# A change to a kernel

A Trainium2 kernel in raw Bass. Each change is traced through the code before it is run; then its result is given, and at the end why.

## The inputs

From the reference program:

~~~python
D_MODEL = 1024
BATCH = 1
SEQ = 1024
DEPTH = 2
DEC_BATCH = 8
DEC_SEQ = 1
PAST_LEN = 4096
PAGE_SIZE = 128
N_AB = (DEPTH + 1) // 2
N_C = DEPTH // 2
SB_HEADS = 8
SB_HEAD_DIM = 64
SB_WIDTH = SB_HEADS * SB_HEAD_DIM
SB_BLOCK = 128
SB_LOGIT_BIAS_INIT = -8.0
GDN_HEADS = 4
GDN_DK = 128
GDN_DV = 128
GDN_WIDTH = GDN_HEADS * GDN_DV
GDN_CONV_DIM = GDN_HEADS * (2 * GDN_DK + GDN_DV)
CONV_W = 4
GDN_CHUNK = 64
AB_SIZES = (SB_WIDTH, SB_WIDTH, SB_WIDTH, SB_WIDTH, GDN_CONV_DIM, GDN_WIDTH, GDN_HEADS, GDN_HEADS)
AB_IN = 4 * SB_WIDTH + GDN_CONV_DIM + GDN_WIDTH + 2 * GDN_HEADS
AB_OUT = SB_WIDTH + GDN_WIDTH
RET_HEADS = 4
RET_DK = D_MODEL // RET_HEADS
RET_DV = 2 * D_MODEL // RET_HEADS
RET_WIDTH = RET_HEADS * RET_DV
RET_CHUNK = 128
ROPE_BASE = 10000.0
C_SIZES = (RET_HEADS * RET_DK, RET_HEADS * RET_DK, RET_WIDTH, RET_WIDTH)
C_IN = 2 * RET_HEADS * RET_DK + 2 * RET_WIDTH
MEM_LEN = 256
XA_HEADS = 4
XA_HEAD_DIM = D_MODEL // XA_HEADS
NORM_EPS = 1e-6
~~~

The reference program's inputs, by name, type and shape:

~~~text
x_prompt: float32 [1, 1024, 1024]
x_sample: float32 [8, 1, 1024]
mem_prompt: float32 [1, 256, 1024]
cache_sb_k: float32 [1, 320, 128, 8, 64]
cache_sb_v: float32 [1, 320, 128, 8, 64]
state_gdn: float32 [1, 8, 4, 128, 128]
state_gdn_conv: float32 [1, 8, 3, 1536]
state_ret: float32 [1, 8, 4, 256, 512]
cache_mem_k: float32 [2, 8, 256, 4, 256]
cache_mem_v: float32 [2, 8, 256, 4, 256]
page_table: int32 [8, 32]
norm_mix_g: float32 [2, 1024]
norm_xa_g: float32 [2, 1024]
w_in_ab: float32 [1, 1024, 4104]
sb_logit_bias: float32 [1, 8]
conv_w_gdn: float32 [1, 4, 1536]
gdn_a_log: float32 [1, 4]
gdn_dt_bias: float32 [1, 4]
gdn_norm_g: float32 [1, 128]
w_out_ab: float32 [1, 1024, 1024]
w_in_c: float32 [1, 1024, 6144]
ret_norm_g: float32 [1, 512]
w_out_c: float32 [1, 2048, 1024]
xa_wq: float32 [2, 1024, 1024]
xa_wk: float32 [2, 1024, 1024]
xa_wv: float32 [2, 1024, 1024]
xa_wo: float32 [2, 1024, 1024]
norm_final_g: float32 [1024]
~~~

## The kernel

This version passes the check below. Parts that the changes do not touch are left out, as marked.

~~~python
import concourse.bass as bass
import numpy as np
from concourse import mybir
from contextlib import ExitStack
D = 1024
T = 1024
S = 8
NT = T + S
MEM = 256
PAST_PAGES = 32
PAGE = 128
N_PHYS = 320
SBH, SBD = 8, 64
GH = 4
XH, XD = 4, 256
RH = 4
KT = D // 128
NCH = 3
CH = NT // NCH
CHUNK = 128
# ... lines 21 to 23 left out
GDN_SCALE = 128 ** -0.5
AB_Q, AB_K, AB_GATES, AB_V, AB_QKV = 0, 4, 8, 9, 13
AB_Z = 25
AB_GZ = 29
AB_TILES = 33
C_Q, C_K, C_V, C_PLAIN, C_Z, C_TILES = 0, 8, 16, 32, 32, 48
# ... lines 30 to 36 stand in the diff
CONST_W = _at
def constants():
    c = np.zeros((128, CONST_W), np.float32)
    p = np.arange(128)[:, None]
    f = np.arange(128)[None, :]
    def put(name, value):
        a, b = CONST[name]
        c[:value.shape[0], a:b] = value
# ... lines 45 to 47 left out
    put("neg_tri", -(p >= f).astype(np.float32))
    put("tri", (p <= f).astype(np.float32))
    put("strict_up", (p < f).astype(np.float32))
    lv = []
    for n in range(7):
        b = 1 << n
        lv.append(((p // (2 * b) == f // (2 * b)) & (p // b % 2 == 1) & (f // b % 2 == 0)).astype(np.float32))
# ... lines 55 to 62 stand in the diff
def rope_tables():
    inv = np.float32(10000.0) ** (-np.arange(128, dtype=np.float32) / np.float32(128))
    pos = np.concatenate([np.arange(T), np.full(S, PAST_PAGES * PAGE)]).astype(np.float32)
    ang = inv.astype(np.float32)[:, None] * pos[None, :]
    return np.stack([np.cos(ang), np.sin(ang)], axis=1).astype(np.float32)
RETC_W = 128 + 128 + 3
def retention_tables():
# ... lines 70 to 72 left out
    scale = np.float32(XD ** -0.5)
# ... lines 74 to 81 left out
class Kit:
    used = ()
    def semaphore(self, name):
        s = self.nc.alloc_semaphore(name)
        self.used = (*self.used, s)
        return s
    def recycle(self, most=100):
# ... lines 89 to 101 left out
def loop(eng, n, body):
    body(0, True)
    if n > 1:
        with eng.Fori(1, n) as i:
            body(i, False)
def dram_tile(ap, t):
    return ap[bass.ds(t, 1)].rearrange("o p n -> (o p) n")
def linear(k, w, w0, n_tiles, hi, lo, tokens, n_chunks, func=None, out=None, out0=0, resid=None):
# ... lines 110 to 112 left out
    with ExitStack() as ctx:
        def sb(name, shape, dt=f32):
            return ctx.enter_context(nc.sbuf_tensor(k.name(name), shape, dt))
        def sem(name):
            return [k.semaphore(k.name(f"{name}{u}")) for u in range(2)]
# ... lines 118 to 121 left out
        loaded, hi_done, lo_done = sem("w_loaded"), sem("w_hi_done"), sem("w_lo_done")
        mm_done, evac_done, stored = sem("mm_done"), sem("evac_done"), sem("stored")
        ps = k.ps
        def acc(u):
            return ps[:, 3 * u:3 * u + n_chunks, 0:ch]
        block = ctx.enter_context(nc.Block())
        @block.sync
        def _(sp):
            def store(i, u):
                sp.wait_ge(evac_done[u], i + 1)
                sp.dma_start(dram_tile(out, out0 + 2 * i + u), stage[:, u, :]).then_inc(stored[u], 16)
# ... lines 133 to 163 left out
                def body(i, first, us):
                    for u in us:
                        hi_of(i, first, (u,))
                        split_lo(dve, i, u, first)
# ... lines 168 to 180 left out
            def _(act):
                seq(act, n_tiles, split_hi(act, act.copy))
            @block.gpsimd
            def _(pool):
                def body(i, first, us):
                    for u in us:
                        split_lo(pool, i, u, first)
                seq(pool, n_tiles, body)
# ... lines 189 to 217 left out
        def sb(name, shape):
            return ctx.enter_context(nc.sbuf_tensor(k.name(name), shape, f32))
        def sem(name):
            return k.semaphore(k.name(name))
# ... lines 222 to 225 left out
        y_done, hi_done, lo_done, stored = sem("y_done"), sem("hi_done"), sem("lo_done"), [sem("st0"), sem("st1")]
        x, ps, ones = k.x, k.ps, k.c("ones")
        block = ctx.enter_context(nc.Block())
# ... lines 229 to 279 left out
def load_split(k, src, src0, hi, lo, tokens):
# ... lines 281 to 283 left out
    with ExitStack() as ctx:
        y = ctx.enter_context(nc.sbuf_tensor(k.name("in_raw"), [128, SLOTS, tokens], f32))
        loaded = [k.semaphore(k.name(f"loaded{u}")) for u in range(SLOTS)]
        hi_done = k.semaphore(k.name("hi_done"))
        lo_done = k.semaphore(k.name("lo_done"))
        block = ctx.enter_context(nc.Block())
        @block.sync
        def _(sp):
            for kt in range(KT):
                if kt >= SLOTS:
                    sp.wait_ge(lo_done, kt - SLOTS + 1)
                sp.dma_start(y[:, kt % SLOTS, :], src[src0 + kt]).then_inc(loaded[kt % SLOTS], 16)
        @block.scalar
        def _(act):
            for kt in range(KT):
                act.wait_ge(loaded[kt % SLOTS], 16 * (kt // SLOTS + 1))
                act.copy(hi[:, kt, :], y[:, kt % SLOTS, :]).then_inc(hi_done, 1)
# ... lines 301 to 309 left out
    nc, ALU, AF, f32, f32r, ps = k.nc, k.ALU, k.AF, k.f32, k.f32r, k.ps
# ... lines 311 to 321 left out
        _, c, i = SB_STEPS[t % NS]
# ... lines 323 to 326 left out
        def sb(name, shape, dt=f32):
            return ctx.enter_context(nc.sbuf_tensor(k.name(name), shape, dt))
        def sem(name):
            return k.semaphore(k.name(name))
# ... lines 331 to 334 left out
        vt, gate, gated = sb("v_t", [128, T]), sb("gate", [128, T]), sb("gated", [128, T])
# ... lines 336 to 346 left out
        bias_in, v_in, gate_in, tables_done, vt_done, vnext_done, vtok_done = (
            sem(x) for x in ("bias_in", "v_in", "gate_in", "tables", "vt_done", "vnext", "vtok_done"))
        z_done, zc_done, e_done, l_done, sp_done, hi_done, lo_done = (
            sem(x) for x in ("z", "zc", "e", "l", "sp", "sp_hi", "sp_lo"))
        acc_done, sum_done, a_done, av_done, og_done, stored, zeroed = (
            sem(x) for x in ("acc", "sum", "a", "av", "og", "stored", "zeroed"))
        block = ctx.enter_context(nc.Block())
# ... lines 354 to 365 left out
            def store(p):
                sp.dma_start(dram_tile(og, p)[:, 0:T], gated[:, :]).then_inc(stored, 16)
# ... lines 368 to 502 left out
            def values(p):
                dve.wait_ge(vnext_done, 2 * p + 2)
                dve.wait_ge(av_done, NS * p)
                dve.tensor_copy(vtok[:, :, :], vnext[:, :, :]).then_inc(vtok_done, 1)
# ... lines 507 to 542 left out
            def values(p, half, bank, dst):
                act.wait_ge(vt_done, 2 * p + half + 1)
                act.copy(dst[:, 4 * half:4 * half + 4].rearrange("p t n -> p (t n)"), ps[:, bank, :]).then_inc(vnext_done, 1)
# ... lines 546 to 619 left out
    nc, ALU, AF, f32, f32r, ps = k.nc, k.ALU, k.AF, k.f32, k.f32r, k.ps
# ... lines 621 to 627 left out
        def sb(name, shape, dt=f32):
            return ctx.enter_context(nc.sbuf_tensor(k.name(name), shape, dt))
        def sem(name):
            return k.semaphore(k.name(name))
# ... lines 632 to 635 left out
        pt = sb("page_table", [1, S * NP], mybir.dt.int32)
        qs, gate = sb("qs", [128, 4, S]), sb("gate", [128, 4, S])
# ... lines 638 to 640 left out
        prod = sb("prod", [128, G * 512])
# ... lines 642 to 644 left out
        om = sb("masked", [128, 512])
        osT, gated = sb("osT", [128, 4, S]), sb("gated", [128, 4, S])
        loaded = [sem(f"w_loaded{n}") for n in range(NPOS)]
        hi_done, lo_done, mm_done, evac_done = sem("w_hi"), sem("w_lo"), sem("mm"), sem("evac")
        stored = [sem(f"w_stored{n}") for n in range(5)]
# ... lines 650 to 653 left out
        k_in, v_in = [sem("k_in0"), sem("k_in1")], [sem("v_in0"), sem("v_in1")]
        block = ctx.enter_context(nc.Block())
# ... lines 656 to 766 left out
                dve.tensor_tensor(om[:, :], ps[:, OB, :], k.c("sb_diag"), ALU.mult).then_inc(om_done, 1)
# ... lines 768 to 911 left out
        def sb(name, shape):
            return ctx.enter_context(nc.sbuf_tensor(k.name(name), shape, f32))
        def sem(name):
            return [k.semaphore(k.name(f"{name}{u}")) for u in range(2)]
# ... lines 916 to 922 left out
        loaded, chain, y_done, act_done, tail_done, stored = (
            sem(n) for n in ("loaded", "chain", "y", "silu", "tail", "stored"))
        zeroed = k.semaphore(k.name("zeroed"))
        block = ctx.enter_context(nc.Block())
# ... lines 927 to 954 left out
        def _(pool):
            pool.memset(x[:, :, 0:3], 0.0).then_inc(zeroed, 1)
# ... lines 957 to 992 left out
    nc, ALU, AF, f32, ps = k.nc, k.ALU, k.AF, k.f32, k.ps
    N = GH
    with ExitStack() as ctx:
        def sb(name, shape):
            return ctx.enter_context(nc.sbuf_tensor(k.name(name), shape, f32))
        def sem(name):
            return [k.semaphore(k.name(f"{name}{u}")) for u in range(2)]
        x, sq, r, y = (sb(n, [128, 2, NT]) for n in ("l2_x", "l2_sq", "l2_r", "l2_y"))
        loaded, sq_done, ss_done, log_done, r_done, y_done, stored = (
            sem(n) for n in ("loaded", "sq", "ss", "log", "r", "y", "stored"))
        block = ctx.enter_context(nc.Block())
# ... lines 1004 to 1058 left out
    nc, ALU, AF, f32, ps = k.nc, k.ALU, k.AF, k.f32, k.ps
# ... lines 1060 to 1062 left out
        def sb(name, shape):
            return ctx.enter_context(nc.sbuf_tensor(k.name(name), shape, f32))
# ... lines 1065 to 1075 left out
    nc, ALU, AF, f32, ps = k.nc, k.ALU, k.AF, k.f32, k.ps
    NG, NTT = NCK * GH, NCK + 1
    with ExitStack() as ctx:
        def sb(name, shape):
            return ctx.enter_context(nc.sbuf_tensor(k.name(name), shape, f32))
        def sem(name):
            return k.semaphore(k.name(name))
# ... lines 1083 to 1092 left out
            sem(n) for n in ("loaded", "zeroed", "transposed", "gt", "x", "clip", "e", "u", "ru", "rest", "rest2",
                             "ln", "log1p", "sp", "al", "g", "sums", "row", "row_copied", "c0", "c1", "c2", "c3",
                             "c1b", "beta", "eg", "sel", "sel_sum", "gs"))
        block = ctx.enter_context(nc.Block())
        rows = lambda v: v[:, None, :].broadcast_to((128, NTT, GH))
        flat = lambda v: v[:, 0:NCK, :].rearrange("p t h -> p (t h)")
        @block.sync
        def _(sp):
            sp.dma_start(raw[:, :], ab[AB_GATES][0:8, :]).then_inc(loaded, 16)
            sp.dma_start(al[:, :], a_log.broadcast_to((128, GH))).then_inc(loaded, 16)
            sp.dma_start(db[:, :], dt_bias.broadcast_to((128, GH))).then_inc(loaded, 16)
        @block.gpsimd
        def _(pool):
            pool.memset(gt[:, NCK, :], 0.0).then_inc(zeroed, 1)
# ... lines 1107 to 1190 left out
    nc, ALU, AF, f32, ps = k.nc, k.ALU, k.AF, k.f32, k.ps
# ... lines 1192 to 1194 left out
        def sb(name, shape):
            return ctx.enter_context(nc.sbuf_tensor(k.name(name), shape, f32))
        def sem(name):
            return k.semaphore(k.name(name))
        q, kk, v = (sb(n, [128, GH, 2 * CHUNK]) for n in ("gq", "gk", "gv"))
        col = sb("gcol", [128, 4, NP])
# ... lines 1201 to 1204 left out
        loaded, col_done, diff_done, clip_done, exp_done, dec_done = (
            sem(n) for n in ("loaded", "col", "diff", "clip", "exp", "dec"))
        kk_done, qk_done, a0_done, attn_done = sem("kk"), sem("qk"), sem("a0d"), sem("attn")
        bm_done, p1_done, m1_done, p2_done, p3_done, t_done, tt_done = (
            sem(n) for n in ("bm", "p1", "m1d", "p2", "p3", "td", "ttd"))
        kt_done, vt_done, kbe_done, kd_done, vb_done, w_done, u_done, wc_done, uc_done, er_done, qe_done = (
            sem(n) for n in ("kt", "vt", "kbed", "kd", "vbd", "w", "u", "wc", "uc", "er", "qe"))
# ... lines 1212 to 1226 left out
        block = ctx.enter_context(nc.Block())
# ... lines 1228 to 1274 left out
                            dve.tensor_tensor(t_[:, :, :], mask(k.c("ident")), m1[:, :, :], ALU.subtract).then_inc(t_done, 1)
# ... lines 1276 to 1281 left out
                        dve.tensor_tensor(tt[:, :, :], mask(k.c("ident")), banks(2), ALU.subtract).then_inc(tt_done, 1)
# ... lines 1283 to 1349 left out
def gdn_states(k, conv, og, gains, ab, cols, gs, state_in, state_p, state_s, w_all, u_all, attn_all, qe_all, kd_all):
    k.recycle()
    nc, ALU, AF, f32, ps = k.nc, k.ALU, k.AF, k.f32, k.ps
    NS = GH * S
    with ExitStack() as outer:
        o_all = outer.enter_context(nc.sbuf_tensor(k.name("gdn_o"), [128, GH, NT], f32))
        with ExitStack() as ctx:
            def sb(name, shape):
                return ctx.enter_context(nc.sbuf_tensor(k.name(name), shape, f32))
            def sem(name):
                return k.semaphore(k.name(name))
# ... lines 1361 to 1415 left out
            def _(sp):
                sp.wait_ge(s_done, NCK + 1)
                sp.dma_start(state_p, s[:, NCK % 2]).then_inc(stored, 16)
                sp.wait_ge(stored, 16)
        with ExitStack() as ctx:
            def sb(name, shape):
                return ctx.enter_context(nc.sbuf_tensor(k.name(name), shape, f32))
            def sem(name):
                return k.semaphore(k.name(name))
# ... lines 1425 to 1428 left out
                sem(n) for n in ("loaded", "ks", "dec", "m", "d", "vn", "rows", "st", "o", "oc", "stored"))
# ... lines 1430 to 1478 left out
            def _(act):
                act.wait_ge(o_done, 1)
                act.copy(o_all[:, :, T:NT], ps[:, 1, 0:NS].rearrange("p (h s) -> p h s", h=GH)).then_inc(oc_done, 1)
        head_norms(k, o_all, GH, 1, gains, G_GDN, ab, AB_GZ, og, GH)
def head_norms(k, o, groups, subs, gains, g_col, gate, gate0, og, og0):
    k.recycle()
    nc, ALU, AF, f32, ps = k.nc, k.ALU, k.AF, k.f32, k.ps
    N = groups * subs
    with ExitStack() as ctx:
        def sb(name, shape):
            return ctx.enter_context(nc.sbuf_tensor(k.name(name), shape, f32))
        def sem(name):
            return k.semaphore(k.name(name))
# ... lines 1492 to 1494 left out
        loaded, stored = [sem("ld0"), sem("ld1")], [sem("st0"), sem("st1")]
        block = ctx.enter_context(nc.Block())
        @block.sync
        def _(sp):
            def store(t):
                sp.wait_ge(y_done, t + 1)
                sp.dma_start(og[og0 + t], y[:, t % 2, :]).then_inc(stored[t % 2], 16)
# ... lines 1502 to 1512 left out
        def _(act):
# ... lines 1514 to 1520 left out
            for g in range(groups):
# ... lines 1522 to 1526 left out
                act.activation(r[:, g % 2, :].rearrange("p (c n) -> p c n", c=NCH), ps[:, 3 * (g % 2):3 * (g % 2) + 3, 0:CH],
                               AF.Ln, bias=k.c("eps"), scale=1.0 / (128 * subs)).then_inc(log_done, 1)
                act.wait_ge(log_done, g + 1)
                act.activation(r[:, g % 2, :], r[:, g % 2, :], AF.Exp, scale=-0.5).then_inc(r_done, 1)
# ... lines 1531 to 1542 left out
        def _(dve):
            for t in range(N):
# ... lines 1545 to 1547 left out
                if t >= 2:
                    dve.wait_ge(stored[t % 2], 16 * (t // 2))
                gc = g_col + j
                dve.scalar_tensor_tensor(y[:, t % 2, :], o[:, t, :], gains[:, gc:gc + 1], r[:, g % 2, :], ALU.mult,
                                         ALU.mult).then_inc(n_done, 1)
# ... lines 1553 to 1803 stand in the diff
        def sb(name, shape):
            return ctx.enter_context(nc.sbuf_tensor(k.name(name), shape, f32))
        cs = sb("rope", [128, 2, NT])
        qk = [(sb("ret_q", [128, 2, NT]), sb("ret_k", [128, 2, NT])) for _ in range(2)]
        x, t = sb("rot_x", [128, 2, 2, NT]), sb("rot_t", [128, 2, NT])
# ... lines 1809 to 1812 left out
def rotate(eng, ALU, cs, x, t, dst, waits, parts, done):
    n = 0
    for j in range(2):
        eng.wait_ge(waits[j], 16)
        for half, (a, b, op) in enumerate(((0, 1, ALU.subtract), (1, 0, ALU.add))):
# ... lines 1818 to 1823 left out
            eng.tensor_tensor(dst[j][:, half, :], t[:, 0], t[:, 1], op).then_inc(done, 1)
def rotary(k, cc, rope, cs, x, t, q, kk):
    k.recycle()
    nc = k.nc
    with ExitStack() as ctx:
        table = k.semaphore(k.name("table"))
        loaded = [k.semaphore(k.name(f"loaded{j}")) for j in range(2)]
        parts, done = k.semaphore(k.name("products")), k.semaphore(k.name("rotated"))
        block = ctx.enter_context(nc.Block())
        @block.sync
        def _(sp):
            sp.dma_start(cs[:, :, :], rope).then_inc(table, 16)
            for j, t0 in enumerate((C_Q, C_K)):
                sp.dma_start(x[:, j], cc[t0:t0 + 2].rearrange("t p n -> p t n")).then_inc(loaded[j], 16)
        @block.vector
        def _(dve):
            dve.wait_ge(table, 16)
            rotate(dve, k.ALU, cs, x, t, (q, kk), loaded, parts, done)
def retention_head(k, cc, h, ret_const, q, kk, og, gains, state_in, state_p, state_s, rotation):
    k.recycle()
    nc, ALU, AF, f32, ps = k.nc, k.ALU, k.AF, k.f32, k.ps
    NSL = 4
    NV = 4
    DV = 4
    assert NCK == S
    with ExitStack() as ctx:
        def sb(name, shape):
            return ctx.enter_context(nc.sbuf_tensor(k.name(name), shape, f32))
        def sem(name):
            return k.semaphore(k.name(name))
        rc = sb("ret_c", [128, RETC_W])
        vt = sb("ret_vt", [128, NV, DV, 128])
# ... lines 1856 to 1867 left out
        v_in = [sem(f"v_in{u}") for u in range(NV)]
        out_stored, new_stored = ([sem(f"{n}{u}") for u in range(2)] for n in ("out_st", "new_st"))
        old_in = [sem(f"old{j}") for j in range(NSL)]
        i_done, in_done, kt_done, kz_done, vt_done, v_done, qx_done, o_done, ds_done, s_done = (
            sem(n) for n in ("i", "inner", "kt", "kz", "vt", "v", "qx", "o", "ds", "s"))
        sq_done, ss_done, log_done, r_done, y_done, out_done = (sem(n) for n in ("sq", "ss", "log", "r", "y", "out"))
        ks_done, rows_done, scaled, new_done, so_done = (sem(n) for n in ("ks", "rows", "scaled", "new", "so"))
# ... lines 1875 to 1882 left out
        block = ctx.enter_context(nc.Block())
        @block.sync
        def _(sp):
            def values(c):
# ... lines 1887 to 2063 left out
        def _(act):
# ... lines 2065 to 2074 left out
            def scale(n):
# ... lines 2076 to 2085 left out
            def inverse_root(c):
# ... lines 2087 to 2090 left out
                act.activation(rr, ps[:, 1, SS:SS + width(c)], AF.Ln, bias=k.c("eps"),
                               scale=1.0 / (128 * DV)).then_inc(log_done, 1)
# ... lines 2093 to 2109 left out
            def _(pool):
                cs, x, t, *qk = rotation
                rotate(pool, ALU, cs, x, t, qk, x_in, parts, rotated)
# ... lines 2113 to 2123 left out
def trunk_program(nc, ins, outs, upto=99):
    k = Kit()
    k.nc, k.ALU, k.AF, k.AX = nc, mybir.AluOpType, mybir.ActivationFunctionType, mybir.AxisListType
# ... lines 2127 to 2129 left out
    def name(x):
        count[0] += 1
        return f"{x}_{count[0]}"
    k.name = name
    with ExitStack() as ctx:
        def scratch(n, shape):
            return nc.dram_tensor(n, shape, f32, kind="Internal").ap()
        ab = scratch("ab", (AB_TILES, 128, NT))
        cc = scratch("cc", (C_TILES, 128, NT))
        og = scratch("og", (16, 128, NT))
        xq = scratch("xq", (KT, 128, NT))
        conv = scratch("conv", (12, 128, NT))
        k.ps = ctx.enter_context(nc.psum_tensor("ps", [128, 8, 512], f32))
# ... lines 2143 to 2147 left out
        def load_residual(x, *more):
            with ExitStack() as stack:
                got = k.semaphore(name("residual_loaded"))
                block = stack.enter_context(nc.Block())
                @block.sync
                def _(sp):
                    for dst, src in ((x[:, :, :], ins["x_t"].rearrange("t p n -> p t n")), *more):
                        sp.dma_start(dst, src).then_inc(got, 16)
                    sp.wait_ge(got, 16 * (1 + len(more)))
# ... lines 2157 to 2162 left out
        with a as hi, b as lo, c as m_hi, d as m_lo:
            with nc.sbuf_tensor("layer0_in", [128, KT, NT], f32) as x:
# ... lines 2165 to 2188 left out
        def project_out(w, w0, tile0):
            a, b = halves(NT)
            with a as hi, b as lo:
                load_split(k, og, tile0, hi, lo, NT)
                linear(k, w, w0, KT, hi, lo, NT, NCH, resid=x)
        def cross_attention(layer):
            a, b = halves(NT)
# ... lines 2196 to 2203 stand in the diff
        if upto < 6:
            return
        a, b = halves(NT)
        with a as hi, b as lo:
            norm(k, gains, G_MIX + KT, hi, lo)
            linear(k, ins["w_c"], 0, C_PLAIN, hi, lo, NT, NCH, func=AF.Copy, out=cc)
# ... lines 2210 to 2217 left out
def copy_out(k, pairs):
    nc = k.nc
    with ExitStack() as ctx:
        done = ctx.enter_context(nc.semaphore(k.name("copied")))
        block = ctx.enter_context(nc.Block())
        @block.sync
        def _(sp):
            for dst, src in pairs:
                sp.dma_start(dst, src).then_inc(done, 16)
            sp.wait_ge(done, 16 * len(pairs))
def weight_tiles(w):
    kk, f = w.shape
# ... lines 2230 to 2239 left out
def kernel(**inputs):
# ... lines 2241 to 2244 left out
    ins = {n: nc.dram_tensor(f"in_{n}", arrays[n].shape, mybir.dt.from_np(arrays[n].dtype), kind="ExternalInput").ap()
           for n in INPUTS}
    outs = {n: nc.dram_tensor(f"out_{n}", shape, mybir.dt.float32, kind="ExternalOutput").ap()
# ... lines 2248 to 2252 left out
def layout(inputs):
# ... lines 2254 to 2256 left out
    q, kk, v, z, qkv, gz, ga, gb = (w[:, cuts[j]:cuts[j + 1]] for j in range(8))
# ... lines 2258 to 2289 left out
def unpack(got):
    y = from_tiles(got["y_t"])
    kv, vv = from_tiles(got["sb_k_t"]), from_tiles(got["sb_v_t"])
    mem = [from_tiles(got["mem_kv_t"][8 * j:8 * j + 8]) for j in range(4)]
# ... lines 2294 to 2303 left out
~~~

## The check

Each version is built for the chip and then run in the instruction-level simulator with its race detector on. The run must end, and the outputs must be finite and agree with the reference within bounds. A version can fail by a data race, a semaphore race, a deadlock, NaN or inf, wrong values, a read of memory that it has not written, or a refusal by the build. The simulator fills memory that was never written with NaN and refuses most reads of bytes that still belong to an earlier tile. The race detector takes semaphore waits and drains, with what follows from them, as order. Queue order serves between TensorE's matmuls and transposes, except in the row-tile case below; on another engine it does not order a compute instruction's write after an earlier compute instruction's read, whatever the distance. It also counts as data races, when nothing orders them, two engines on one PSUM bank and 32-partition quadrant, reads included; two matmuls from different row tiles of one tiling mode into one bank and quadrant; and two Pool instructions in which different Q7 cores both read or both write the same 16 partitions, the cores being counted from each operand's start partition. A wait on an engine's compute instruction covers its earlier compute instructions. Most reads of SBUF or PSUM bytes last written under another tensor's name are refused, padding included.

## Change 1, to the kernel above

~~~diff
--- before.py
+++ after.py
@@ -30,7 +30,7 @@
 CONST = {}
 _at = 0
 for _name, _n in (("ident", 128), ("ones", 128), ("neg_ones", 128), ("neg_tri", 128), ("tri", 128),
-                  ("strict_up", 128), ("levels", 7 * 128), ("sb_diag", 512), ("xa_diag", 1024), ("eps", 1),
+                  ("strict_up", 128), ("levels", 7 * 128), ("sb_diag", 512), ("xs_diag", 512), ("xs_pick", S), ("eps", 1),
                   ("gq_scale", 2)):
     CONST[_name] = (_at, _at + _n)
     _at += _n
@@ -55,8 +55,8 @@
     put("levels", np.concatenate(lv, axis=1))
     on = (p // 32 == p % 32 // 8) & (np.arange(512)[None, :] // 64 == p % 8)
     put("sb_diag", on.astype(np.float32))
-    h = np.arange(4)[:, None]
-    put("xa_diag", (np.arange(1024)[None, :] // 256 == h).astype(np.float32))
+    put("xs_diag", (p < 64) * (p // 32 * 2 + np.arange(512)[None, :] // 256 == p % 4).astype(np.float32))
+    put("xs_pick", ((p < 64) & (p % 32 // XH == np.arange(S)[None, :])).astype(np.float32))
     put("eps", np.full((128, 1), EPS, np.float32))
     put("gq_scale", np.broadcast_to(np.array([128 ** -0.5, 1.0], np.float32), (128, 2)))
     return c
@@ -1553,251 +1553,305 @@
                 dve.wait_ge(n_done, t + 1)
                 dve.wait_ge(loaded[t % 2], 16 * (t // 2 + 1))
                 dve.tensor_tensor(y[:, t % 2, :], y[:, t % 2, :], z[:, t % 2, :], ALU.mult).then_inc(y_done, 1)
-def xa_prompt(k, xq, kv, kv0, og):
+def cross_attend(k, xq, kv, kv0, mem_k, mem_v, s0, og):
     k.recycle()
     nc, ALU, AF, f32, ps = k.nc, k.ALU, k.AF, k.f32, k.ps
-    NB = T // 128
+    NB = 4
+    BT = NB * 128
+    PER = T // BT
+    NBATCH = XH * PER
     MB = MEM // 128
+    NR = S * XH
+    NKV = 4
+    SCALE = XD ** -0.5
+    HALF = D // 2
+    MID = NBATCH // 2
+    PV_SLOTS = [(MID, 2)] + [(n, j) for n in range(MID + 1, NBATCH) for j in range(3)]
+    assert len(PV_SLOTS) > S and 2 * MID == S
     with ExitStack() as ctx:
         def sb(name, shape):
             return ctx.enter_context(nc.sbuf_tensor(k.name(name), shape, f32))
         def sem(name):
             return k.semaphore(k.name(name))
-        q = sb("xa_q", [128, 2, T])
-        kk, vt = sb("xa_k", [128, 2, MEM]), sb("xa_vt", [128, 2, MEM])
+        q = sb("xa_q", [128, 2, 2, T])
+        kk, vt = sb("xa_k", [128, 2, 2, MEM]), sb("xa_vt", [128, 2, 2, MEM])
         v = sb("xa_v", [128, MB, XD])
-        p = sb("xa_p", [128, NB, MEM])
-        pt = sb("xa_pt", [128, MB, T])
-        mx, nmx, sm, rs = (sb(n, [128, NB]) for n in ("xa_mx", "xa_nmx", "xa_sum", "xa_rs"))
-        o = sb("xa_o", [128, 2, T])
-        (loaded, vt_done, v_done, s_done, mx_done, nmx_done, e_done, rs_done, p_done, t_done, pt_done, o_done,
-         oc_done, stored) = (sem(n) for n in ("loaded", "vt", "v", "s", "mx", "nmx", "e", "rs", "p", "t", "pt", "o",
-                                              "oc", "stored"))
+        p = sb("xa_p", [128, 2, NB, MEM])
+        pt = sb("xa_pt", [128, MB, BT])
+        mx, nmx, sm, rs = (sb(n, [128, 2, NB]) for n in ("xa_mx", "xa_nmx", "xa_sum", "xa_rs"))
+        o = sb("xa_o", [128, 2, 2, BT])
+        head_in, stored = ([sem(f"{n}{u}") for u in range(2)] for n in ("head_in", "stored"))
+        (vt_done, v_done, s_done, mx_done, nmx_done, e_done, rs_done, p_done, t_done, pt_done, o_done, oc_done) = (
+            sem(n) for n in ("vt", "v", "s", "mx", "nmx", "e", "rs", "p", "t", "pt", "o", "oc"))
+        qs = sb("xs_q", [128, KT, S])
+        cached = sb("xs_kv", [128, NKV, MB, D])
+        prod = sb("xs_prod", [128, MB, D])
+        z = sb("xs_z", [128, MB, NR])
+        zt = sb("xs_zt", [NR, MEM])
+        smx, snmx, ssm, srs = (sb(n, [NR, 1]) for n in ("xs_mx", "xs_nmx", "xs_sum", "xs_rs"))
+        spt = sb("xs_pt", [128, MB, NR])
+        om = sb("xs_masked", [2 * NR, HALF])
+        so = sb("xs_o", [128, KT, S])
+        cached_in = [sem(f"cached{j}") for j in range(NKV)]
+        (q_in, rows_done, dot_done, zt_done, smx_done, snmx_done, se_done, srs_done, sp_done, st_done, spt_done,
+         pv_done, om_done, col_done, so_done, so_stored) = (
+            sem(n) for n in ("q_in", "rows", "dot", "zt", "smx", "snmx", "se", "srs", "sp", "st", "spt", "pv", "om",
+                             "col", "so", "so_st"))
         block = ctx.enter_context(nc.Block())
         @block.sync
         def _(sp):
-            def body(h, first):
-                if not first:
-                    sp.wait_ge(oc_done, 4 * h)
+            def head(h):
+                u = h % 2
+                if h >= 2:
+                    sp.wait_ge(s_done, PER * (h - 1))
+                    sp.wait_ge(vt_done, h - 1)
+                for dst, src in ((q, xq[2 * h:2 * h + 2, :, 0:T]), (kk, kv[kv0 + 2 * h:kv0 + 2 * h + 2]),
+                                 (vt, kv[kv0 + 8 + 2 * h:kv0 + 8 + 2 * h + 2])):
+                    sp.dma_start(dst[:, u], src.rearrange("t p n -> p t n")).then_inc(head_in[u], 16)
+            def cache(i):
+                if i >= S + NKV:
+                    sp.wait_ge(pv_done, i - S - NKV + 1)
+                elif i >= NKV:
+                    sp.wait_ge(dot_done, i - NKV + 1)
+                src = mem_k[s0 + i] if i < S else mem_v[s0 + i - S]
+                sp.dma_start(cached[:, i % NKV], src.rearrange("(b p) n -> p b n", p=128)).then_inc(cached_in[i % NKV], 16)
+            def store(n):
+                sp.wait_ge(oc_done, n + 1)
+                sp.dma_start(og[2 * (n // PER):2 * (n // PER) + 2, :, BT * (n % PER):BT * (n % PER) + BT]
+                             .rearrange("t p n -> p t n"), o[:, n % 2]).then_inc(stored[n % 2], 16)
+            head(0)
+            sp.dma_start(qs[:, :, :], xq[:, :, T:NT].rearrange("t p n -> p t n")).then_inc(q_in, 16)
+            cache(0)
+            cache(1)
+            head(1)
+            cache(2)
+            cache(3)
+            for n in range(NBATCH):
+                if n >= 1:
+                    store(n - 1)
+                if n % PER == 0 and 2 <= n // PER + 1 < XH:
+                    head(n // PER + 1)
                 for j in range(2):
-                    sp.dma_start(q[:, j, :], dram_tile(xq, 2 * h + j)[:, 0:T]).then_inc(loaded, 16)
-                    sp.dma_start(kk[:, j, :], dram_tile(kv, kv0 + 2 * h + j)).then_inc(loaded, 16)
-                    sp.dma_start(vt[:, j, :], dram_tile(kv, kv0 + 8 + 2 * h + j)).then_inc(loaded, 16)
-                sp.wait_ge(oc_done, 4 * h + 4)
-                for j in range(2):
-                    sp.dma_start(dram_tile(og, 2 * h + j)[:, 0:T], o[:, j, :]).then_inc(stored, 16)
-            loop(sp, XH, body)
-            sp.wait_ge(stored, 32 * XH)
+                    if NKV + 2 * n + j < 2 * S:
+                        cache(NKV + 2 * n + j)
+            store(NBATCH - 1)
+            sp.wait_ge(so_done, S)
+            sp.dma_start(og[0:KT, :, T:NT].rearrange("t p n -> p t n"), so[:, :, :]).then_inc(so_stored, 16)
+            sp.wait_ge(so_stored, 16)
+            for u in range(2):
+                sp.wait_ge(stored[u], 16 * (NBATCH // 2))
         @block.tensor
         def _(pe):
-            def body(h, first):
-                pe.wait_ge(loaded, 96 * (h + 1))
+            def scores(n):
+                h = n // PER
+                if n % PER == 0:
+                    pe.wait_ge(head_in[h % 2], 48 * (h // 2 + 1))
+                if n >= 1:
+                    pe.wait_ge(e_done, NB * n)
+                for b in range(NB):
+                    a = BT * (n % PER) + 128 * b
+                    for j in range(2):
+                        last = pe.matmul(ps[:, b // 2, MEM * (b % 2):MEM * (b % 2) + MEM], q[:, h % 2, j, a:a + 128],
+                                         kk[:, h % 2, j, :], start=(j == 0), stop=(j == 1))
+                last.then_inc(s_done, 1)
+            def values(h):
+                if h >= 1:
+                    pe.wait_ge(oc_done, PER * h)
                 for m in range(MB):
                     for j in range(2):
                         last = pe.transpose(ps[:, 4, (2 * m + j) * 128:(2 * m + j) * 128 + 128],
-                                            vt[:, j, 128 * m:128 * m + 128], k.c("ident"))
+                                            vt[:, h % 2, j, 128 * m:128 * m + 128], k.c("ident"))
                 last.then_inc(vt_done, 1)
-                def scores(b):
-                    if b >= 2:
-                        pe.wait_ge(e_done, NB * h + b - 1)
-                    for j in range(2):
-                        last = pe.matmul(ps[:, b % 2, 0:MEM], q[:, j, 128 * b:128 * b + 128], kk[:, j, :],
-                                         start=(j == 0), stop=(j == 1))
-                    last.then_inc(s_done, 1)
-                def transposes(b):
-                    pe.wait_ge(p_done, NB * h + b + 1)
-                    if b >= 2:
-                        pe.wait_ge(pt_done, NB * h + b - 1)
+            def transposes(n):
+                pe.wait_ge(p_done, n + 1)
+                if n >= 1:
+                    pe.wait_ge(pt_done, n)
+                for m in range(MB):
+                    for b in range(NB):
+                        last = pe.transpose(ps[:, 2 + m, 128 * b:128 * b + 128], p[:, n % 2, b, 128 * m:128 * m + 128],
+                                            k.c("ident"))
+                last.then_inc(t_done, 1)
+            def outputs(n):
+                pe.wait_ge(pt_done, n + 1)
+                if n % PER == 0:
+                    pe.wait_ge(v_done, n // PER + 1)
+                if n >= 1:
+                    pe.wait_ge(oc_done, n)
+                for j in range(2):
                     for m in range(MB):
-                        last = pe.transpose(ps[:, 2 + b % 2, 128 * m:128 * m + 128], p[:, b, 128 * m:128 * m + 128],
-                                            k.c("ident"))
-                    last.then_inc(t_done, 1)
-                def outputs(c):
-                    pe.wait_ge(pt_done, NB * h + 4 * c + 4)
-                    for j in range(2):
-                        for m in range(MB):
-                            last = pe.matmul(ps[:, 4 + 2 * c + j, :], v[:, m, 128 * j:128 * j + 128],
-                                             pt[:, m, 512 * c:512 * c + 512], start=(m == 0), stop=(m == MB - 1))
-                        last.then_inc(o_done, 1)
-                scores(0)
-                scores(1)
-                pe.wait_ge(v_done, h + 1)
-                for b in range(NB):
-                    transposes(b)
-                    if b + 2 < NB:
-                        scores(b + 2)
-                    if b == 5:
-                        outputs(0)
-                outputs(1)
-            loop(pe, XH, body)
+                        last = pe.matmul(ps[:, 4 + j, :], v[:, m, 128 * j:128 * j + 128], pt[:, m, :], start=(m == 0),
+                                         stop=(m == MB - 1))
+                last.then_inc(o_done, 1)
+            def rows(s):
+                if s == 0:
+                    pe.wait_ge(q_in, 16)
+                else:
+                    pe.wait_ge(dot_done, s)
+                for f in range(KT):
+                    last = pe.matmul(ps[:, 6 + f // 4, f % 4 * 128:f % 4 * 128 + 128],
+                                     qs[:, f, s:s + 1].broadcast_to((128, 128)), k.c("ident"), start=True, stop=True)
+                last.then_inc(rows_done, 1)
+            def sample_weights_in():
+                pe.wait_ge(dot_done, S)
+                for m in range(MB):
+                    last = pe.transpose(ps[0:NR, 6, 128 * m:128 * m + 128], z[:, m, :], k.c("ident"))
+                last.then_inc(zt_done, 1)
+            def sample_weights_out():
+                pe.wait_ge(sp_done, 1)
+                for m in range(MB):
+                    last = pe.transpose(ps[:, 7, NR * m:NR * m + NR], zt[:, 128 * m:128 * m + 128],
+                                        k.c("ident")[0:NR, 0:NR])
+                last.then_inc(st_done, 1)
+            def weighted(s):
+                pe.wait_ge(cached_in[(S + s) % NKV], 16 * ((S + s) // NKV + 1))
+                if s == 0:
+                    pe.wait_ge(spt_done, 1)
+                else:
+                    pe.wait_ge(om_done, s)
+                for m in range(MB):
+                    for c in range(2):
+                        last = pe.matmul(ps[NR * c:NR * c + NR, 6, :], spt[:, m, :],
+                                         cached[:, s % NKV, m, HALF * c:HALF * c + HALF], start=(m == 0),
+                                         stop=(m == MB - 1), skip_group_check=True)
+                last.then_inc(pv_done, 1)
+            def columns(s):
+                pe.wait_ge(om_done, s + 1)
+                if s == 0:
+                    pe.wait_ge(spt_done, 1)
+                else:
+                    pe.wait_ge(so_done, s)
+                for f in range(KT):
+                    r0 = NR * (f // 4)
+                    last = pe.matmul(ps[:, 7, f:f + 1], om[r0:r0 + NR, f % 4 * 128:f % 4 * 128 + 128],
+                                     k.c("xs_pick")[r0:r0 + NR, s:s + 1], start=True, stop=True)
+                last.then_inc(col_done, 1)
+            def beside(n, j):
+                if n < MID and j != 1:
+                    rows(2 * n + j // 2)
+                if n == MID and j == 0:
+                    sample_weights_in()
+                if n == MID and j == 1:
+                    sample_weights_out()
+                if (n, j) in PV_SLOTS:
+                    i = PV_SLOTS.index((n, j))
+                    if i < S:
+                        weighted(i)
+                    if 1 <= i <= S:
+                        columns(i - 1)
+            scores(0)
+            for n in range(NBATCH):
+                if n % PER == 0:
+                    values(n // PER)
+                if n + 1 < NBATCH:
+                    scores(n + 1)
+                beside(n, 0)
+                transposes(n)
+                beside(n, 1)
+                outputs(n)
+                beside(n, 2)
         @block.vector
         def _(dve):
-            def body(h, first):
-                if not first:
-                    dve.wait_ge(pt_done, NB * h)
-                def maximum(b):
-                    dve.wait_ge(s_done, NB * h + b + 1)
-                    dve.tensor_reduce(mx[:, b:b + 1], ps[:, b % 2, 0:MEM], k.AX.X, ALU.max).then_inc(mx_done, 1)
-                    dve.wait_ge(mx_done, NB * h + b + 1)
-                    dve.tensor_scalar(nmx[:, b:b + 1], mx[:, b:b + 1], -XD ** -0.5, None, ALU.mult).then_inc(nmx_done, 1)
-                maximum(0)
-                maximum(1)
-                for b in range(NB):
-                    dve.wait_ge(e_done, NB * h + b + 1)
-                    dve.reciprocal(rs[:, b:b + 1], sm[:, b:b + 1]).then_inc(rs_done, 1)
-                    dve.wait_ge(rs_done, NB * h + b + 1)
-                    dve.tensor_scalar(p[:, b, :], p[:, b, :], rs[:, b:b + 1], None, ALU.mult).then_inc(p_done, 1)
-                    if b + 2 < NB:
-                        maximum(b + 2)
-                    if b >= 1:
-                        copy_pt(h, b - 1)
-                copy_pt(h, NB - 1)
-            def copy_pt(h, b):
-                dve.wait_ge(t_done, NB * h + b + 1)
-                dve.tensor_copy(pt[:, :, 128 * b:128 * b + 128],
-                                ps[:, 2 + b % 2, 0:MEM].rearrange("p (m n) -> p m n", m=MB)).then_inc(pt_done, 1)
-            loop(dve, XH, body)
-        @block.scalar
-        def _(act):
-            def body(h, first):
-                act.wait_ge(vt_done, h + 1)
-                act.copy(v[:, :, :].rearrange("p m d -> p (m d)"), ps[:, 4, :]).then_inc(v_done, 1)
-                for b in range(NB):
-                    act.wait_ge(nmx_done, NB * h + b + 1)
-                    act.activation(p[:, b, :], ps[:, b % 2, 0:MEM], AF.Exp, bias=nmx[:, b:b + 1], scale=XD ** -0.5,
-                                   accum_out=sm[:, b:b + 1]).then_inc(e_done, 1)
-                    if b == 7:
-                        outputs(h, 0, first)
-                outputs(h, 1, first)
-            def outputs(h, c, first):
-                if c == 0 and not first:
-                    act.wait_ge(stored, 32 * h)
-                for j in range(2):
-                    act.wait_ge(o_done, 4 * h + 2 * c + j + 1)
-                    act.copy(o[:, j, 512 * c:512 * c + 512], ps[:, 4 + 2 * c + j, :]).then_inc(oc_done, 1)
-            loop(act, XH, body)
-def xa_sample(k, xq, mem_k, mem_v, s0, og):
-    k.recycle()
-    nc, ALU, AF, f32, ps = k.nc, k.ALU, k.AF, k.f32, k.ps
-    MB = MEM // 128
-    NR = S * XH
-    with ExitStack() as ctx:
-        def sb(name, shape):
-            return ctx.enter_context(nc.sbuf_tensor(k.name(name), shape, f32))
-        def sem(name):
-            return k.semaphore(k.name(name))
-        qs = sb("xs_q", [128, KT, S])
-        qr = sb("xs_q_rows", [128, 2, D])
-        kc, vc = sb("xs_k", [128, 2, MB, D]), sb("xs_v", [128, 2, MB, D])
-        prod = sb("xs_prod", [128, MB, D])
-        z = sb("xs_z", [128, MB, NR])
-        zt = sb("xs_zt", [NR, MEM])
-        mx, nmx, sm, rs = (sb(n, [NR, 1]) for n in ("xs_mx", "xs_nmx", "xs_sum", "xs_rs"))
-        pt = sb("xs_pt", [128, MB, NR])
-        om = sb("xs_masked", [XH, D])
-        o = sb("xs_o", [128, KT, S])
-        (q_in, qb_done, qr_done, prod_done, z_done, zt_done, mx_done, nmx_done, e_done, rs_done, p_done, t_done,
-         pt_done, pv_done, om_done, col_done, o_done, stored) = (
-            sem(n) for n in ("q_in", "qb", "qr", "prod", "z", "ztd", "mx", "nmx", "e", "rs", "p", "t", "ptd", "pv",
-                             "om", "col", "o", "stored"))
-        k_in, v_in = [sem("k0"), sem("k1")], [sem("v0"), sem("v1")]
-        block = ctx.enter_context(nc.Block())
-        @block.sync
-        def _(sp):
-            sp.dma_start(qs[:, :, :], xq[:, :, T:NT].rearrange("t p n -> p t n")).then_inc(q_in, 16)
-            for s in range(S):
-                if s >= 2:
-                    sp.wait_ge(prod_done, s - 1)
-                sp.dma_start(kc[:, s % 2], mem_k[s0 + s].rearrange("(b p) n -> p b n", p=128)).then_inc(k_in[s % 2], 16)
-            for s in range(S):
-                if s >= 2:
-                    sp.wait_ge(pv_done, s - 1)
-                sp.dma_start(vc[:, s % 2], mem_v[s0 + s].rearrange("(b p) n -> p b n", p=128)).then_inc(v_in[s % 2], 16)
-            sp.wait_ge(o_done, S)
-            sp.dma_start(og[0:KT, :, T:NT].rearrange("t p n -> p t n"), o[:, :, :]).then_inc(stored, 16)
-            sp.wait_ge(stored, 16)
-        @block.tensor
-        def _(pe):
-            pe.wait_ge(q_in, 16)
-            for s in range(S):
-                if s >= 2:
-                    pe.wait_ge(qr_done, s - 1)
-                for f in range(KT):
-                    last = pe.matmul(ps[:, 2 * (s % 2) + f // 4, f % 4 * 128:f % 4 * 128 + 128],
-                                     qs[:, f, s:s + 1].broadcast_to((128, 128)), k.c("ident"), start=True, stop=True)
-                last.then_inc(qb_done, 1)
-            pe.wait_ge(z_done, S)
-            for m in range(MB):
-                last = pe.transpose(ps[0:NR, 4, 128 * m:128 * m + 128], z[:, m, :], k.c("ident"))
-            last.then_inc(zt_done, 1)
-            pe.wait_ge(p_done, 1)
-            for m in range(MB):
-                last = pe.transpose(ps[:, 5, NR * m:NR * m + NR], zt[:, 128 * m:128 * m + 128],
-                                    k.c("ident")[0:NR, 0:NR])
-            last.then_inc(t_done, 1)
-            pe.wait_ge(pt_done, 1)
-            def columns(s):
-                pe.wait_ge(om_done, s + 1)
+            def maxima(n):
+                dve.wait_ge(s_done, n + 1)
+                if n >= 2:
+                    dve.wait_ge(e_done, NB * (n - 1))
+                dve.tensor_reduce(mx[:, n % 2, :], ps[:, 0:2, :].rearrange("p b (c m) -> p (b c) m", c=2), k.AX.X,
+                                  ALU.max).then_inc(mx_done, 1)
+                dve.wait_ge(mx_done, n + 1)
+                dve.tensor_scalar(nmx[:, n % 2, :], mx[:, n % 2, :], -SCALE, None, ALU.mult).then_inc(nmx_done, 1)
+            def weights(n):
+                dve.wait_ge(e_done, NB * (n + 1))
+                dve.reciprocal(rs[:, n % 2, :], sm[:, n % 2, :]).then_inc(rs_done, 1)
+                dve.wait_ge(rs_done, n + 1)
+                dve.tensor_tensor(p[:, n % 2], p[:, n % 2], rs[:, n % 2, :, None].broadcast_to((128, NB, MEM)),
+                                  ALU.mult).then_inc(p_done, 1)
+            def dots(s):
+                dve.wait_ge(cached_in[s % NKV], 16 * (s // NKV + 1))
+                dve.wait_ge(rows_done, s + 1)
                 if s >= 1:
-                    pe.wait_ge(o_done, s)
-                for f in range(KT):
-                    last = pe.matmul(ps[:, 6, f:f + 1], om[:, f * 128:f * 128 + 128], k.c("ones")[0:XH, 0:1],
-                                     start=True, stop=True)
-                last.then_inc(col_done, 1)
-            for s in range(S):
-                pe.wait_ge(v_in[s % 2], 16 * (s // 2 + 1))
-                if s >= 2:
-                    pe.wait_ge(om_done, s - 1)
-                for c in range(2):
-                    for m in range(MB):
-                        last = pe.matmul(ps[0:XH, 2 * (s % 2) + c, :], pt[:, m, XH * s:XH * s + XH],
-                                         vc[:, s % 2, m, 512 * c:512 * c + 512], start=(m == 0), stop=(m == MB - 1))
-                last.then_inc(pv_done, 1)
-                if s >= 1:
-                    columns(s - 1)
-            columns(S - 1)
-        @block.scalar
-        def _(act):
-            for s in range(S):
-                act.wait_ge(qb_done, s + 1)
-                if s >= 2:
-                    act.wait_ge(prod_done, s - 1)
-                act.copy(qr[:, s % 2, :].rearrange("p (b n) -> p b n", b=2),
-                         ps[:, 2 * (s % 2):2 * (s % 2) + 2, :]).then_inc(qr_done, 1)
-            act.wait_ge(nmx_done, 1)
-            act.activation(zt[:, :], ps[0:NR, 4, 0:MEM], AF.Exp, bias=nmx[:, :], scale=XD ** -0.5,
-                           accum_out=sm[:, :]).then_inc(e_done, 1)
-            act.wait_ge(t_done, 1)
-            act.copy(pt[:, :, :].rearrange("p m n -> p (m n)"), ps[:, 5, 0:MB * NR]).then_inc(pt_done, 1)
-            for s in range(S):
-                act.wait_ge(col_done, s + 1)
-                act.copy(o[:, :, s], ps[:, 6, 0:KT]).then_inc(o_done, 1)
-        @block.vector
-        def _(dve):
-            for s in range(S):
-                dve.wait_ge(k_in[s % 2], 16 * (s // 2 + 1))
-                dve.wait_ge(qr_done, s + 1)
-                if s >= 1:
-                    dve.wait_ge(z_done, s)
-                dve.tensor_tensor(prod[:, :, :], kc[:, s % 2], qr[:, s % 2, None, :].broadcast_to((128, MB, D)),
-                                  ALU.mult).then_inc(prod_done, 1)
-                dve.wait_ge(prod_done, s + 1)
-                dve.tensor_reduce(z[:, :, XH * s:XH * s + XH], prod[:, :, :].rearrange("p m (h d) -> p m h d", h=XH),
-                                  k.AX.X, ALU.add).then_inc(z_done, 1)
-            dve.wait_ge(zt_done, 1)
-            dve.tensor_reduce(mx[:, :], ps[0:NR, 4, 0:MEM], k.AX.X, ALU.max).then_inc(mx_done, 1)
-            dve.wait_ge(mx_done, 1)
-            dve.tensor_scalar(nmx[:, :], mx[:, :], -XD ** -0.5, None, ALU.mult).then_inc(nmx_done, 1)
-            dve.wait_ge(e_done, 1)
-            dve.reciprocal(rs[:, :], sm[:, :]).then_inc(rs_done, 1)
-            dve.wait_ge(rs_done, 1)
-            dve.tensor_scalar(zt[:, :], zt[:, :], rs[:, :], None, ALU.mult).then_inc(p_done, 1)
-            for s in range(S):
+                    dve.wait_ge(dot_done, s)
+                for m in range(MB):
+                    for h in range(XH):
+                        f = slice(XD * h, XD * h + XD)
+                        last = dve.scalar_tensor_tensor(prod[:, m, f], cached[:, s % NKV, m, f], 1.0,
+                                                        ps[:, 6 + h // 2, XD * (h % 2):XD * (h % 2) + XD], ALU.mult,
+                                                        ALU.mult, accum_out=z[:, m, XH * s + h:XH * s + h + 1])
+                last.then_inc(dot_done, 1)
+            def sample_max():
+                dve.wait_ge(zt_done, 1)
+                dve.tensor_reduce(smx[:, :], ps[0:NR, 6, 0:MEM], k.AX.X, ALU.max).then_inc(smx_done, 1)
+                dve.wait_ge(smx_done, 1)
+                dve.tensor_scalar(snmx[:, :], smx[:, :], -SCALE, None, ALU.mult).then_inc(snmx_done, 1)
+            def sample_weights():
+                dve.wait_ge(se_done, 1)
+                dve.reciprocal(srs[:, :], ssm[:, :]).then_inc(srs_done, 1)
+                dve.wait_ge(srs_done, 1)
+                dve.tensor_scalar(zt[:, :], zt[:, :], srs[:, :], None, ALU.mult).then_inc(sp_done, 1)
+            def masked(s):
                 dve.wait_ge(pv_done, s + 1)
                 if s >= 1:
                     dve.wait_ge(col_done, s)
-                dve.tensor_tensor(om[:, :].rearrange("h (c n) -> h c n", c=2), ps[0:XH, 2 * (s % 2):2 * (s % 2) + 2, :],
-                                  k.c("xa_diag")[0:XH, :].rearrange("h (c n) -> h c n", c=2), ALU.mult).then_inc(om_done, 1)
+                dve.tensor_tensor(om[:, :], ps[0:2 * NR, 6, :], k.c("xs_diag")[0:2 * NR, :], ALU.mult).then_inc(om_done, 1)
+            def beside(n, j):
+                if n < MID and j != 1:
+                    dots(2 * n + j // 2)
+                if n == MID and j == 0:
+                    sample_max()
+                    sample_weights()
+                if (n, j) in PV_SLOTS and PV_SLOTS.index((n, j)) < S:
+                    masked(PV_SLOTS.index((n, j)))
+            maxima(0)
+            weights(0)
+            for n in range(NBATCH):
+                if n + 1 < NBATCH:
+                    maxima(n + 1)
+                beside(n, 0)
+                if n + 1 < NBATCH:
+                    weights(n + 1)
+                beside(n, 1)
+                beside(n, 2)
+        @block.scalar
+        def _(act):
+            def exponentials(n):
+                act.wait_ge(nmx_done, n + 1)
+                if n >= 2:
+                    act.wait_ge(t_done, n - 1)
+                for b in range(NB):
+                    act.activation(p[:, n % 2, b, :], ps[:, b // 2, MEM * (b % 2):MEM * (b % 2) + MEM], AF.Exp,
+                                   bias=nmx[:, n % 2, b:b + 1], scale=SCALE,
+                                   accum_out=sm[:, n % 2, b:b + 1]).then_inc(e_done, 1)
+            def copy_out(n):
+                act.wait_ge(o_done, n + 1)
+                if n >= 2:
+                    act.wait_ge(stored[n % 2], 16 * (n // 2))
+                act.copy(o[:, n % 2], ps[:, 4:6, :]).then_inc(oc_done, 1)
+            def beside(n, j):
+                if n == MID and j == 0:
+                    act.wait_ge(snmx_done, 1)
+                    act.activation(zt[:, :], ps[0:NR, 6, 0:MEM], AF.Exp, bias=snmx[:, :], scale=SCALE,
+                                   accum_out=ssm[:, :]).then_inc(se_done, 1)
+                if n == MID and j == 1:
+                    act.wait_ge(st_done, 1)
+                    act.copy(spt[:, :, :].rearrange("p m n -> p (m n)"), ps[:, 7, 0:MB * NR]).then_inc(spt_done, 1)
+                if (n, j) in PV_SLOTS and 1 <= PV_SLOTS.index((n, j)) <= S:
+                    s = PV_SLOTS.index((n, j)) - 1
+                    act.wait_ge(col_done, s + 1)
+                    act.copy(so[:, :, s], ps[:, 7, 0:KT]).then_inc(so_done, 1)
+            exponentials(0)
+            for n in range(NBATCH):
+                if n >= 1:
+                    copy_out(n - 1)
+                if n % PER == 0:
+                    act.wait_ge(vt_done, n // PER + 1)
+                    act.copy(v[:, :, :].rearrange("p m d -> p (m d)"), ps[:, 4, :]).then_inc(v_done, 1)
+                if n + 1 < NBATCH:
+                    exponentials(n + 1)
+                beside(n, 0)
+                act.wait_ge(t_done, n + 1)
+                act.copy(pt[:, :, :], ps[:, 2:4, :]).then_inc(pt_done, 1)
+                beside(n, 1)
+                beside(n, 2)
+            copy_out(NBATCH - 1)
 def retention(k, cc, og, gains, rope, ret_const, state_in, state_p, state_s):
     nc, f32 = k.nc, k.f32
     with ExitStack() as ctx:
@@ -2196,8 +2250,7 @@
             with a as hi, b as lo:
                 norm(k, gains, G_XA + KT * layer, hi, lo)
                 linear(k, ins["w_xq"], KT * layer, KT, hi, lo, NT, NCH, func=AF.Copy, out=xq)
-            xa_prompt(k, xq, outs["mem_kv_t"], 16 * layer, og)
-            xa_sample(k, xq, ins["mem_k"], ins["mem_v"], S * layer, og)
+            cross_attend(k, xq, outs["mem_kv_t"], 16 * layer, ins["mem_k"], ins["mem_v"], S * layer, og)
             project_out(ins["w_xo"], KT * layer, 0)
         project_out(ins["w_oab"], 0, 0)
         cross_attention(0)
~~~

### Trace

1. The diff by hunk.
   - Constants: `xa_diag` (1024) goes. `xs_diag` (512, 64 live rows) and `xs_pick` (8) come.
   - Main hunk: `xa_prompt` and `xa_sample` become one block, `cross_attend`. Prompt work runs in 8 batches: scores in banks 0-1, weight transposes in 2-3, values and outputs in 4-5. The sample part uses banks 6-7. New rings are `q`, `kk`, `vt`, `p`, `mx`, `nmx`, `sm`, `rs`, `o` (2 slots each) and `cached` (4 slots).
   - `trunk_program`: one call replaces two.

2. Constants by number. NR = 32. `xs_diag` row p, column c is 1 where p < 64 and `p // 32 * 2 + c // 256 == p % 4`. Rows 0-31 hold output columns 0-511 (heads 0, 1) and rows 32-63 hold columns 512-1023 (heads 2, 3). A row within its 32 is 4·s + h, so `p % 4` is the head. `xs_pick` selects `p % 32 // 4 == s`. The values agree with the layout.

3. Head loads. PER = 2, NBATCH = 8, MID = 4. `head(2)` overwrites slot 0 after s_done ≥ 2 (scores 0, 1) and vt_done ≥ 1. `head(3)` waits for 4 and 2. `scores` waits `48 * (h // 2 + 1)`: 48, 48, 96, 96, and each head adds 3·16 to its own slot's semaphore. `values(h)` follows `scores(2h)`, so its input has landed. This closes.

4. Does the cached ring deliver the right item? Items 0-7 are keys and 8-15 are values, in slot i % 4. `cache(4)` waits dot_done 1, `cache(11)` waits 8, `cache(12)` waits pv_done 1, `cache(15)` waits 4. `weighted(0)` waits cached_in[0] ≥ 48, the third item of slot 0 (item 8). `weighted(7)` waits for 64 on slot 3, item 15. All match.

5. Can the sync queue block? At n = 4 it runs store(3), head(3), cache(12) and cache(13), the last waiting pv_done 2, which comes at slot (5, 0). Head 3 has already been issued. At n = 5 it runs store(4), then cache(14) and cache(15), needing pv_done 4 at (6, 0). `copy_out(5)` needs store(3), and `copy_out(6)` needs store(4), issued before cache(14). `weighted(4)` needs item 12, already issued. No cycle shows.

6. Prompt banks and buffers. `scores(n)` waits e_done 4n, covering ScalarE's reads of banks 0-1, and those exponentials waited on nmx_done, hence after VectorE's read. `transposes(n)` waits pt_done n for banks 2-3. `outputs(n)` waits oc_done n for 4-5, and v_done on even n. `values(h)` waits oc_done 2h. `exponentials(n)` waits t_done n-1, which covers p slot reuse and, through p_done, the reads of `sm` and `rs`. `maxima(n)` waits e_done 4(n-1) before reusing `mx` and `nmx`. ScalarE's overwrite of `pt` waits t_done n+1, and that transpose follows `outputs(n-1)` on TensorE. All are closed.

7. Sample dots. `rows(s)` waits dot_done s before rewriting banks 6-7; `dots(s)` waits rows_done s+1. `scalar_tensor_tensor` takes one SBUF and one PSUM tensor, legal for VectorE. The 8 instructions of one s write disjoint parts of `prod` and of `z`; `prod` reuse waits dot_done s. All columns of `z` are written before `sample_weights_in`, which waits dot_done 8.

8. Middle phase at n = 4. Bank 6 gets the transposed logits; VectorE reads after zt_done, ScalarE after snmx_done. Bank 7 gets the transposed weights after sp_done. `weighted(0)` and `columns(0)` wait spt_done 1, after both readers. VectorE at (4, 0) waits se_done, which ScalarE issues after `exponentials(5)`; that needs nmx_done 6, given by `maxima(5)` earlier. No deadlock.

9. `weighted(s)`: contraction over all 128 partitions, outputs at partitions 0-31 and 32-63 of bank 6. These are different column tiles with the same full row extent. The interleaved m, c order starts groups in different quadrants, and the Trainium skill's PSUM page makes the zero region bank × quadrant, so the second start clears nothing of the first group. The later reader waits pv_done. Closed.

10. `columns(s)`: could its eight matmuls conflict with each other? The code has `r0 = NR * (f // 4)`, then `pe.matmul(ps[:, 7, f:f + 1], om[r0:r0 + NR, ...], k.c("xs_pick")[r0:r0 + NR, s:s + 1], ...)`. For f = 0..3 both operands span partitions 0-31; for f = 4..7 they span partitions 32-63. The contraction is 32 rows, so the start partition puts the first four in row tile 0 and the last four in row tile 32, with one tiling mode (32 rows, 128 columns). Every output is `ps[:, 7, f:f+1]`: 128 partitions, all four quadrants of bank 7.

11. Does anything order f = 3 before f = 4? The only waits are before the f loop: om_done s+1 and spt_done 1 or so_done s. `then_inc(col_done, 1)` sits on f = 7 alone. Queue order is all that remains, and the check does not accept it across row tiles of one tiling mode in one bank and quadrant. The Trainium skill's PSUM page says two TensorE writes from different row tiles of one tiling mode into one bank and quadrant collide, silently giving wrong sums at one or two columns. Disjoint columns do not help, as the hazard is per bank × quadrant. The old code contracted `om[0:XH]`, always at partition 0, so its eight matmuls shared one row tile. Nothing in the new code closes this pair.

12. Remaining places. `masked(s)` waits pv_done s+1 and col_done s; ScalarE's `so` copy waits col_done s+1, and `columns(s)` waits so_done s. Output DMAs are waited on at the end. New semaphores number 36; large tiles total about 90 KiB with hi/lo already released, so space is not tight.

13. Weighing. Ring counts, other bank handovers and the phase change close. The row-tile pair inside `columns(0)`, reached in the first cross attention, is unordered on every schedule. The forecast is a PSUM data race between matmul f = 3 (row tile 0) and f = 4 (row tile 32) in bank 7.

Verdict before the run: it fails with a data race (chance of passing: 10 in 100).

### Result

The version failed with a data race.

~~~text
PsumBankConflict: PSUM bank conflict (core 0): PE WRITE(ps) and the earlier PE WRITE(ps) both use PSUM bank 7, partitions 0-31, and nothing orders them: the earlier instruction is PE instruction #6648 and engine PE is only synchronized with PE instructions through #6632. PSUM collision: two Tensor Engine matmuls from different row tiles (stationary operands at SBUF partitions 0 and 32, tiling mode 32x128) write the same PSUM bank quadrant (partitions 0-127 and 0-127) without ordering. The PE array runs different row tiles of one tiling mode concurrently; on trn2 this is NRT error 1004 (PSUM_COLLISION) at 4 or more fp32 columns per matmul and silently wrong sums at 1-2 columns.
Prior Instruction I-12090 :  PE Matmult out=[dt.float32@ps_set+3587:[[4096, 128], [1, 1]]] in=[dt.float32@consts_sb_set+2688:[[2699, 32], [1, 1]], dt.float32@xs_masked_434_set+384:[[512, 32], [1, 128]]] start_tensor_calc=True stop_tensor_calc=True tile_size=(32, 128) tile_position=(0, 0) 
Current Instruction I-12091 :  PE Matmult out=[dt.float32@ps_set+3588:[[4096, 128], [1, 1]]] in=[dt.float32@consts_sb_set+89056:[[2699, 32], [1, 1]], dt.float32@xs_masked_434_set+16384:[[512, 32], [1, 128]]] start_tensor_calc=True stop_tensor_calc=True tile_size=(32, 128) tile_position=(32, 0) 
~~~

## Trying a fix

Steps 10 and 11 found it: instructions I-12090 and I-12091 are f = 3 and f = 4 of `columns(0)`, tile positions (0, 0) and (32, 0), both writing bank 7. A repair must give all eight one row tile; a zero-padded `xs_pick` does so without extra waits.

~~~diff
--- before.py
+++ after.py
@@ -31,5 +31,5 @@
 _at = 0
 for _name, _n in (("ident", 128), ("ones", 128), ("neg_ones", 128), ("neg_tri", 128), ("tri", 128),
-                  ("strict_up", 128), ("levels", 7 * 128), ("sb_diag", 512), ("xs_diag", 512), ("xs_pick", S), ("eps", 1),
+                  ("strict_up", 128), ("levels", 7 * 128), ("sb_diag", 512), ("xs_diag", 512), ("xs_pick", 2 * S), ("eps", 1),
                   ("gq_scale", 2)):
     CONST[_name] = (_at, _at + _n)
@@ -57,5 +57,5 @@
     put("sb_diag", on.astype(np.float32))
     put("xs_diag", (p < 64) * (p // 32 * 2 + np.arange(512)[None, :] // 256 == p % 4).astype(np.float32))
-    put("xs_pick", ((p < 64) & (p % 32 // XH == np.arange(S)[None, :])).astype(np.float32))
+    put("xs_pick", (p % 32 // XH + S * (p // 32) == np.arange(2 * S)[None, :]).astype(np.float32))
     put("eps", np.full((128, 1), EPS, np.float32))
     put("gq_scale", np.broadcast_to(np.array([128 ** -0.5, 1.0], np.float32), (128, 2)))
@@ -1722,7 +1722,7 @@
                     pe.wait_ge(so_done, s)
                 for f in range(KT):
-                    r0 = NR * (f // 4)
-                    last = pe.matmul(ps[:, 7, f:f + 1], om[r0:r0 + NR, f % 4 * 128:f % 4 * 128 + 128],
-                                     k.c("xs_pick")[r0:r0 + NR, s:s + 1], start=True, stop=True)
+                    a = S * (f // 4) + s
+                    last = pe.matmul(ps[:, 7, f:f + 1], om[:, f % 4 * 128:f % 4 * 128 + 128],
+                                     k.c("xs_pick")[0:2 * NR, a:a + 1], start=True, stop=True)
                 last.then_inc(col_done, 1)
             def beside(n, j):
~~~

All eight matmuls now contract partitions 0-63 from start partition 0, so they share one row tile and queue order serves. Column S * (f // 4) + s of `xs_pick` is zero on the other 32 rows, and `masked` writes all 64 rows of `om`, so sums stay right and finite. The constants grow by eight columns, 32 bytes a partition. The later sample slots have not yet run, but their waits close on recount. Chance of passing: 90 in 100.

The patched version passed the check.

The patched version passed, which confirms the cause; it was not run on a chip. The patch cures the fault: one row tile and zero entries in `xs_pick` replace two tiles, with no wait added. "A repair must give all eight one row tile" is too strong: a wait for f = 3 before f = 4 would also have ordered the pair. No hunk was tested alone.

## Why change 1 failed

The deciding rule is that TensorE queue order does not serve between matmuls from different row tiles of one tiling mode that write one bank and quadrant. It comes from the check's terms and the Trainium skill's PSUM page. Before the change the tile `om = sb("xs_masked", [XH, D])` was contracted whole from partition 0, so a single row tile protected these matmuls. On a chip the fault is real too: the same page reports silently wrong sums at one or two columns, and each of these matmuls writes one (not run here).

The trace in hindsight. Steps 10 and 11 decided it and hold. One side claim is false: step 5 puts the fourth count of pv_done at the wrong slot, in the words "needing pv_done 4 at (6, 0)". `PV_SLOTS` begins (4, 2), (5, 0), (5, 1), (5, 2), so `weighted(3)` gives pv_done 4 at (5, 2). The no-cycle finding survives. The patched version, which differs from the failing one only in `xs_pick` and `columns`, settles the ring, handover and space doubts of steps 3 to 9 and 12 as far as the check goes.

To carry over. When matmuls contract operands that start at different partitions, check whether two from different row tiles of one tiling mode write one PSUM bank and quadrant with nothing but queue order between them; disjoint output columns do not help.
